# A change to a kernel

A Trainium2 kernel in Tile for eight cores. Each change is traced through the code before it is run; then its result is given, and at the end why.

## The inputs

From the reference program:

~~~python
D_MODEL = 1024
BATCH = 1
SEQ = 1024
DEPTH = 1
D_MIX = D_MODEL
CONV_WIDTH = D_MIX // 2
CONV_K = 3
RWKV_HEAD = 64
RWKV_WIDTH = D_MIX - CONV_WIDTH
RWKV_HEADS = RWKV_WIDTH // RWKV_HEAD
DECAY_LORA = max(32, int(round(1.8 * math.sqrt(RWKV_WIDTH) / 32)) * 32)
AAA_LORA = max(32, int(round(1.8 * math.sqrt(RWKV_WIDTH) / 32)) * 32)
GATE_LORA = max(32, int(round(0.6 * RWKV_WIDTH ** 0.8 / 32)) * 32)
RWKV_COLS = 3 * RWKV_WIDTH + DECAY_LORA + AAA_LORA + GATE_LORA
IN_COLS = 3 * CONV_WIDTH + RWKV_COLS
D_FF = 128 * ((8 * D_MODEL // 3 + 127) // 128)
MACARON_W = 0.5
NORM_EPS = 1e-6
GN_EPS = 64e-5
N_ADA = 9
kernel_name = "hybrid_conv_rwkv7_macaron_adaln"
_first_inputs = setup_float32
~~~

The reference program's inputs, by name, type and shape, before any split over the cores:

~~~text
x: bfloat16 [1, 1024, 1024]
c: bfloat16 [1, 1024]
w_ada: bfloat16 [1, 1024, 9216]
b_ada: bfloat16 [1, 9216]
ffn1_g_pre: bfloat16 [1, 1024]
ffn1_w1: bfloat16 [1, 1024, 2816]
ffn1_w3: bfloat16 [1, 1024, 2816]
ffn1_w2: bfloat16 [1, 2816, 1024]
ffn1_g_post: bfloat16 [1, 1024]
mix_g_pre: bfloat16 [1, 1024]
w_in: bfloat16 [1, 1024, 3232]
conv_w: bfloat16 [1, 3, 512]
mu_shift: bfloat16 [1, 1696]
w0: bfloat16 [1, 512]
w_up: bfloat16 [1, 32, 512]
a0: bfloat16 [1, 512]
a_up: bfloat16 [1, 32, 512]
g_up: bfloat16 [1, 96, 512]
k_k: bfloat16 [1, 512]
k_a: bfloat16 [1, 512]
r_k: bfloat16 [1, 8, 64]
ln_x_w: bfloat16 [1, 512]
ln_x_b: bfloat16 [1, 512]
w_out: bfloat16 [1, 1024, 1024]
mix_g_post: bfloat16 [1, 1024]
ffn2_g_pre: bfloat16 [1, 1024]
ffn2_w1: bfloat16 [1, 1024, 2816]
ffn2_w3: bfloat16 [1, 1024, 2816]
ffn2_w2: bfloat16 [1, 2816, 1024]
ffn2_g_post: bfloat16 [1, 1024]
~~~

## The kernel

This version passes the check below. Parts that the changes do not touch are left out, as marked.

~~~python
import math
import numpy as np
import concourse.bass as bass
from concourse import mybir
bf = mybir.dt.bfloat16
f32 = mybir.dt.float32
i32 = mybir.dt.int32
AF = mybir.ActivationFunctionType
OP = mybir.AluOpType
AX = mybir.AxisListType
RG = [list(range(8))]
KAPPA = math.exp(-0.5)
EPS = 1e-6
GN_EPS = 64e-5
# ... lines 15 to 17 left out
def input_shard_spec():
    M = ("core_a", "core_b", "hbm")
    last2 = (None, M)
    return {
        "c": last2,
        "w_ada": (None, M, None),
# ... lines 24 to 35 left out
        "w_up": (None, None, M),
        "a_up": (None, None, M),
        "g_up": (None, None, M),
    }
def _consts():
    s = np.arange(128)[:, None]
    t = np.arange(128)[None, :]
    ident = np.eye(128)
    ones = np.ones((128, 128))
    onesblk = (s // 64 == t // 64) * 1.0
    n16t = -1.0 * ((s < t) & (s // 16 == t // 16))
    c32t = 1.0 * ((s // 32 == t // 32) & (s // 16 < t // 16))
    c64t = 1.0 * ((s // 64 == t // 64) & (s // 32 < t // 32))
    kk = 1.0 * ((s < t) & (s // 64 == t // 64))
    rr = 1.0 * ((s <= t) & (s // 64 == t // 64))
# ... lines 51 to 79 stand in the diff
    out = outs[0]
    V, S, G, T = nc.vector, nc.scalar, nc.gpsimd, nc.tensor
    I = {k: v for k, v in ins.items()}
    cnp = _consts().astype(ml_dtypes.bfloat16)
    cdram = nc.inline_tensor(cnp, name="kconsts")
    smask_np = np.ones((128, 256), np.float32)
    smask_np[:, ::64] = 0.0
    mdram = nc.inline_tensor(smask_np, name="kscanmask")
    pid = nc.partition_id()
    with (
        tc.sbuf_pool(name="pc", bufs=1) as pc,
        tc.sbuf_pool(name="pw", bufs=1) as pw,
        tc.sbuf_pool(name="p1", bufs=1) as p1,
        tc.sbuf_pool(name="p2", bufs=2) as p2,
        tc.psum_pool(name="pup", bufs=2) as pup,
        tc.psum_pool(name="py", bufs=1) as py,
        tc.psum_pool(name="pch", bufs=1) as pch,
        tc.psum_pool(name="pmx", bufs=4) as pmx,
        tc.manual_schedule(engines=MANUAL),
    ):
        def gate(load, behind):
            tc.add_manual_dep(
                load.ins, behind.ins.name,
                mybir.DependencyInfo(mybir.DependencyClass.Sync, mybir.DependencyReason.DATA), reason="load order")
        cst = pc.tile([128, cnp.shape[1]], bf, name="cst")
# ... lines 105 to 141 stand in the diff
        m_n16t = cst[:, 384:512]
        m_n16 = cst[:, 512:640]
        m_c32t = cst[:, 640:768]
        m_c64t = cst[:, 768:896]
        m_kkr = cst[:, 896:1152]
# ... lines 147 to 207 stand in the diff
            dst = uT[:].rearrange("p k (r f) -> p k r f", r=8)
            with tc.collective(replica_groups=RG, shared_outs=[uT[:]], sems=1) as cc:
                (rv,) = cc.sems
                inc = cc.remote_dma_broadcast_einops(dst, u[:], remote_sem=rv, repeat="R p k f -> S p k R f")
                cc.wait_inc(rv, inc, acquire=[uT[:]])
            return uT
        th = pc.tile([128, 1], f32, name="c_th")
        cond = pc.tile([128, 1], bf, name="cond")
        S.activation(th[:], crow[:], AF.Tanh, scale=0.5)
        V.scalar_tensor_tensor(th[:], th[:], 1.0, crow[:], OP.add, OP.mult)
# ... lines 218 to 228 stand in the diff
            with tc.collective(replica_groups=RG, shared_outs=[every[:]], sems=1) as cc:
                (rv,) = cc.sems
                inc = cc.remote_dma_broadcast_einops(every[:], mine[:], remote_sem=rv, repeat="R p f -> S p R f")
                cc.wait_inc(rv, inc, acquire=[every[:]])
            return every
# ... lines 234 to 268 stand in the diff
        w_in = pc.tile([128, 8, 6, 64], bf, name="w_in")
        w_lo = pc.tile([128, 8, 160], bf, name="w_lo")
        PRr = pc.tile([16, 128], bf, name="PRr")
        G.memset(PRr[:], 0.0)
        PF = pc.tile([128, 32], f32, name="PF")
        wup = pc.tile([64, 64], bf, name="wup")
        gup = pc.tile([96, 64], bf, name="gup")
# ... lines 276 to 291 stand in the diff
                return PRr[a:b, :].rearrange("p (t c) -> p t c", t=2)
            plist = [I[n][0:1, :] for n in ("w0", "a0", "k_k", "k_a", "ln_x_w", "ln_x_b")] + [I["r_k"][0]]
            for i, ap in enumerate(plist):
                nc.sync.dma_start(out=row(i, i + 1), in_=two(ap))
            nc.sync.dma_start(out=row(7, 10), in_=two(I["conv_w"][0]))
            nc.sync.dma_start(out=row(10, 13), in_=two(I["mu_shift"][0][0:1536].rearrange("(i c) -> i c", i=3)[:, bass.ds(pid * 64, 64)]))
            nc.sync.dma_start(out=PRr[13:14, 0:64], in_=I["mu_shift"][0:1, 1536:1600])
            nc.sync.dma_start(out=PRr[14:15, 0:96], in_=I["mu_shift"][0:1, 1600:1696])
            nc.sync.dma_start(out=wup[0:32, :], in_=I["w_up"][0])
# ... lines 301 to 313 stand in the diff
            V.tensor_copy(PF[:, 0:16], pp[:])
            V.tensor_scalar(PF[:, 16:18], PF[:, 0:2], 0.5, None, OP.mult)
            V.tensor_scalar(PF[:, 18:19], PF[:, 3:4], 0.5, None, OP.mult)
            V.tensor_scalar(PF[:, 19:20], PF[:, 3:4], -0.5, 1.0, OP.mult, OP.add)
# ... lines 318 to 323 stand in the diff
            V.tensor_copy(H2, ada[:, 24:32])
            V.tensor_tensor(G2, ada[:, 40:48], vec[:, 96:104], OP.mult)
            V.scalar_tensor_tensor(S3, ada[:, 56:64], 1.0, vec[:, 104:112], OP.add, OP.mult)
            V.tensor_copy(H3, ada[:, 48:56])
            V.scalar_tensor_tensor(G3, ada[:, 64:72], 0.25, vec[:, 112:120], OP.mult, OP.mult)
        def bank_zero(ps, n):
            T.matmul(ps, zeros[:, 0:128], zeros[:, 0:n], start=True, stop=False, skip_group_check=True)
        def new_hid():
            hid = p2.tile([128, 3, 512], bf, name="hid")
            G.memset(hid[96:128, 2, :], 0.0)
            hidR = p2.tile([128, 3, 8, 64], bf, name="hidR")
            return hid, hidR
        def a2a_hid(hid, hidR, m0, m1):
            with tc.collective(replica_groups=RG, shared_outs=[hidR[:, m0:m1]], sems=1) as cc:
                (rv,) = cc.sems
                inc = cc.remote_dma_broadcast_einops(
                    hidR[:, m0:m1], hid[:, m0:m1, :].rearrange("p m (s f) -> p m s f", s=8), remote_sem=rv,
                    rearrange="R p m S f -> S p m R f")
                cc.wait_inc(rv, inc, acquire=[hidR[:, m0:m1]])
        def up(key, uT, hid, hidR, sends, on_first=None):
            w1, w3 = W[key]
            for m in range(3):
                mt = 128 if m < 2 else 96
                ps = []
                for w in (w1, w3):
                    p = pup.tile([128, 512], f32, name="pu", tag="up")
                    for k in range(8):
                        mm = T.matmul(p[:mt, :], w[:, k, 128 * m:128 * m + mt], uT[:, k, :], start=k == 0, stop=k == 7)
                        if on_first is not None:
                            on_first(mm)
                            on_first = None
# ... lines 355 to 360 stand in the diff
                        V.scalar_tensor_tensor(tg[:mt], tg[:mt], 1.0, p[:mt], OP.add, OP.mult)
                V.tensor_tensor(hid[:mt, m, :], tg[:mt], ps[1][:mt], OP.mult)
                for m0, m1 in sends:
                    if m1 == m + 1:
                        a2a_hid(hid, hidR, m0, m1)
        def down(key, hidR, yp, ms, zero):
            w2 = W[key + "_w2"]
            if zero:
                bank_zero(yp[:].rearrange("p k f -> p (k f)"), 512)
            for m in ms:
                mt = 128 if m < 2 else 96
                for r in range(8):
                    for k in range(8):
                        T.matmul(yp[:, k, :], w2[m][:mt, r, 128 * k:128 * k + 128], hidR[:mt, m, r, :], start=False,
# ... lines 375 to 377 left out
        for h in range(2):
            t = pc.tile([128, 2, 64], bf, name=f"lo_own{h}")
            G.memset(t[:], 0.0)
            lo_own.append(t)
        def lora_own(u, h):
            pl = pmx.tile([128, 2, 64], f32, name="pl", tag="mx")
            for k in range(8):
                T.matmul(pl[0:64, 0, :], w_lo[:, k, 0:64], u[:, k, :], start=k == 0, stop=k == 7)
            for k in range(8):
                T.matmul(pl[0:96, 1, :], w_lo[:, k, 64:160], u[:, k, :], start=k == 0, stop=k == 7)
            S.activation(lo_own[h][0:64, 0, :], pl[0:64, 0, :], AF.Copy)
            S.activation(lo_own[h][0:96, 1, :], pl[0:96, 1, :], AF.Copy)
            lg = p2.tile([128, 2, 512], bf, name="lg", tag="hidR")
            dst = lg[:].rearrange("p s (r f) -> p s r f", r=8)
            with tc.collective(replica_groups=RG, shared_outs=[lg[:]], sems=1) as cc:
                (rv,) = cc.sems
                inc = cc.remote_dma_broadcast_einops(dst, lo_own[h][:], remote_sem=rv, repeat="R p s f -> S p s R f")
                cc.wait_inc(rv, inc, acquire=[lg[:]])
            return lg
        state = {"S": None, "praw": None, "pr": None, "lt": None}
        done = set()
        def mixer(uT, lg, h):
# ... lines 400 to 406 stand in the diff
            pairs = ((3, RK[:, 0, :], 0, VP[:, 1, :]), (4, RK[:, 1, :], 2, CC[:, 0, :]), (5, VP[:, 0, :], 1, CC[:, 1, :]))
            for jr, dr, jc, dc in pairs:
                for q in range(2):
                    pr_, pc_ = (64, 0) if q == 0 else (0, 64)
                    for k in range(8):
                        rhs = uT[:, k, 256 * q:256 * q + 256]
                        T.matmul(dr[pr_:pr_ + 64], w_in[:, k, jr, :], rhs, start=k == 0, stop=k == 7)
                        T.matmul(dc[pc_:pc_ + 64], w_in[:, k, jc, :], rhs, start=k == 0, stop=k == 7)
                    yield 1.1, 0.0
            cpre = p1.tile([128, 256], bf, name="cpre")
            S.activation(cpre[:], VP[:, 1, :], AF.Copy)
            tmx = p1.tile([128, 3, 257], f32, name="tmx")
            for i, src in enumerate((RK[:, 0, :], RK[:, 1, :], VP[:, 0, :])):
                S.activation(tmx[:, i, 1:257], src, AF.Copy, scale=pf(10 + i))
            if h == 0:
                G.memset(tmx[64:128, :, 0:1], 0.0)
# ... lines 423 to 425 left out
            carry = p2.tile([128, 3, 1], f32, name="carry")
# ... lines 427 to 429 left out
            for i, src in enumerate((RK[:, 0, :], RK[:, 1, :], VP[:, 0, :])):
                V.scalar_tensor_tensor(mix[:, i, :], src, pf(20 + i), tmx[:, i, 0:256], OP.mult, OP.add)
            r_, k_, v_ = mix[:, 0, :], mix[:, 1, :], mix[:, 2, :]
            ymix = p2.tile([128, 512], bf, name="ymix")
            pr = p2.tile([128, 258], bf, name="pr")
            V.tensor_tensor(pr[:, 2:258], CC[:, 0, :], cpre[:], OP.mult)
            if h == 0:
                G.memset(pr[0:64, 0:2], 0.0)
# ... lines 438 to 449 left out
            ltc = p2.tile([128, 2, 1], f32, name="ltc")
            for s in range(2):
                lt = p1.tile([128, 513], f32, name="lt")
                if h == 0:
                    G.memset(lt[:, 0:1], 0.0)
                else:
                    V.tensor_copy(lt[:, 0:1], st["lt"][:, s, :])
                V.tensor_scalar(lt[:, 1:513], lg[:, s, :], pf(13 + s), None, OP.mult)
                V.scalar_tensor_tensor(lm[:, s, :], lg[:, s, :], pf(23 + s), lt[:, 0:512], OP.mult, OP.add)
                V.tensor_copy(ltc[:, s, :], lt[:, 512:513])
            st["lt"] = ltc
            S.activation(lm[0:32, 0, :], lm[0:32, 0, :], AF.Tanh)
            S.activation(lm[0:96, 1, :], lm[0:96, 1, :], AF.Tanh, scale=0.5)
            V.tensor_scalar(lm[0:96, 1, :], lm[0:96, 1, :], 1.0, None, OP.add)
            yield 0.0, 1.5
            zw = pmx.tile([128, 256], f32, name="zw", tag="mx")
            za = pmx.tile([128, 256], f32, name="za", tag="mx")
            zg = pmx.tile([128, 256], f32, name="zg", tag="mx")
            for q in range(2):
                o = 64 if q == 0 else 0
                cs = slice(256 * q, 256 * q + 256)
                T.matmul(zw[o:o + 64, :], wup[0:32, :], lm[0:32, 0, cs], start=True, stop=True)
                T.matmul(za[o:o + 64, :], wup[32:64, :], lm[32:64, 0, cs], start=True, stop=True)
                T.matmul(zg[o:o + 64, :], gup[:, :], lm[0:96, 1, cs], start=True, stop=True)
            thw = p1.tile([128, 256], f32, name="thw")
            S.activation(thw[:], zw[:], AF.Tanh, bias=pf(16), scale=0.5)
            tha = p1.tile([128, 256], bf, name="tha")
            S.activation(tha[:], za[:], AF.Tanh, bias=pf(17), scale=0.5)
            g_ = p2.tile([128, 256], bf, name="g_")
            S.activation(g_[:], zg[:], AF.Copy)
# ... lines 480 to 483 left out
            G.memset(ep[:, :, 0:1], 1.0)
            S.activation(ep[:, :, 1:65], cum[:].rearrange("p (n c) -> p n c", n=4), AF.Exp, scale=-0.5 * KAPPA)
            en = p1.tile([128, 256], bf, name="en")
            S.activation(en[:], cum[:], AF.Exp, scale=0.5 * KAPPA)
# ... lines 488 to 491 left out
            S.activation(sqk[:], k_, AF.Square, scale=pf(2))
            yield 0.0, 0.8
            pss = pmx.tile([128, 256], f32, name="pss", tag="mx")
            T.matmul(pss[:], onesblk, sqk[:], start=True, stop=True)
# ... lines 496 to 507 left out
            bt = p2.tile([128, 256], bf, name="bt")
            V.tensor_tensor(bt[:], aa[:], en[:], OP.mult)
            kt = p2.tile([128, 256], bf, name="kt")
            V.tensor_tensor(kt[:], k2[:], en[:], OP.mult)
            yield 0.0, 1.0
            ar = p2.tile([128, 2, 2, 128], bf, name="ar")
# ... lines 514 to 521 left out
            Db = ep[:, :, 64:65].to_broadcast([128, 4, 64])
# ... lines 523 to 526 left out
            dD = p2.tile([128, 4, 64], bf, name="dD")
            G.tensor_tensor(dD[:], identq.unsqueeze(1).to_broadcast([128, 4, 64]), Db, OP.mult)
# ... lines 529 to 531 left out
            pbs = pmx.tile([128, 256], f32, name="pbs", tag="mx")
            T.matmul(pbs[:], onesblk, rkb[:], start=True, stop=True)
            bon = p2.tile([128, 256], bf, name="bon")
            V.tensor_tensor(bon[:], pbs[:], v_, OP.mult)
            yield 0.2, 0.0
            pT = pmx.tile([128, 4, 2, 128], bf, name="pT", tag="mx")
            for j in range(2):
                js = slice(128 * j, 128 * j + 128)
                for x, src in enumerate((ar[:, j, 0, :], bh[:, js], kh[:, js], v_[:, js])):
                    T.transpose(pT[:, x, j, :], src, ident)
            RHS = p2.tile([128, 2, 2, 128], bf, name="RHS")
            S.activation(RHS[:, :, :, 0:64].rearrange("p q j c -> p j q c"), pT[:, 0].rearrange("p j (q c) -> p j q c", q=2), AF.Copy)
            Tm = p2.tile([128, 3, 2, 128], bf, name="Tm")
# ... lines 545 to 547 left out
            done.add(("prep", h))
            yield 0.7, 0.0
            yield seq("intra")
            raw = p1.tile([128, 4, 256], bf, name="raw")
            rawk = p1.tile([128, 4, 256], bf, name="rawk")
            X = p1.tile([128, 4, 128], bf, name="X0", tag="vX0")
            for qq in range(2):
                o = slice(64 * qq, 64 * qq + 64)
                P1 = pmx.tile([128, 2, 256], f32, name="P1", tag="mx")
                K1 = pmx.tile([128, 2, 256], f32, name="K1", tag="mx")
                A1 = pmx.tile([128, 2, 128], f32, name="A1", tag="mx")
                for j in range(2):
                    js = slice(128 * j, 128 * j + 128)
                    rhs = ar[o, j, :, :].rearrange("p x c -> p (x c)")
                    T.matmul(P1[:, j, :], bt[o, js], rhs, start=True, stop=True)
                    T.matmul(A1[:, j, :], ar[o, j, 0, :], bt[o, js], start=True, stop=True)
                    T.matmul(K1[:, j, :], kt[o, js], rhs, start=True, stop=True)
                S.activation(raw[:, 2 * qq:2 * qq + 2, :], P1[:], AF.Copy)
                S.activation(rawk[:, 2 * qq:2 * qq + 2, :], K1[:], AF.Copy)
                V.tensor_tensor(X[:, 2 * qq:2 * qq + 2, :], A1[:], m_n16.unsqueeze(1).to_broadcast([128, 2, 128]), OP.mult)
                yield 1.0, 1.0
            def m4(m):
                return m.unsqueeze(1).to_broadcast([128, 4, 128])
            XT = p1.tile([128, 4, 128], bf, name="XT0", tag="vXT0")
            V.tensor_tensor(XT[:], raw[:, :, 0:128], m4(m_n16t), OP.mult)
            M = p1.tile([128, 4, 128], bf, name="M0", tag="vM0")
            MT = p1.tile([128, 4, 128], bf, name="MT0", tag="vMT0")
            V.tensor_tensor(M[:], X[:], m4(ident), OP.add)
            V.tensor_tensor(MT[:], XT[:], m4(ident), OP.add)
            C32T = p1.tile([128, 4, 128], bf, name="C32T")
            C64T = p1.tile([128, 4, 128], bf, name="C64T")
            RBt = p2.tile([128, 4, 128], bf, name="RBt")
            V.tensor_tensor(C32T[:], raw[:, :, 0:128], m4(m_c32t), OP.mult)
            V.tensor_tensor(C64T[:], raw[:, :, 0:128], m4(m_c64t), OP.mult)
# ... lines 582 to 587 stand in the diff
                for b in range(4):
                    for i, (l, r) in enumerate(terms):
                        T.matmul(ps[:, b, :], l[:, b, :] if l is not ident else ident, r[:, b, :], start=i == 0, stop=i == len(terms) - 1)
                o = p1.tile([128, 4, 128], bf, name=name, tag="v" + name.rstrip("0123456789") + str(int(name[-1]) % 2))
                if eng is S:
                    S.activation(o[:], ps[:], AF.Copy, scale=1.0 if scale is None else scale)
                elif scale is None:
                    V.tensor_copy(o[:], ps[:])
                else:
                    V.tensor_scalar(o[:], ps[:], scale, None, OP.mult)
                return o
            for i in range(3):
                X2 = mm4([(XT, X)], f"X{i + 1}", V)
                X2T = mm4([(X, XT)], f"XT{i + 1}", S)
                yield 0.7, 1.0
                M2 = mm4([(ident, M), (X2T, M)], f"M{i + 1}", V)
                MT2 = mm4([(ident, MT), (X2, MT)], f"MT{i + 1}", S)
# ... lines 605 to 608 left out
            M2 = mm4([(ident, M), (MT, T1)], "M4", V)
            MT2 = mm4([(ident, MT), (T1, MT)], "MT4", S)
# ... lines 611 to 614 left out
            MT = mm4([(ident, MT), (T2, MT)], "MT5", V)
            pk = pmx.tile([128, 4, 64], f32, name="pk", tag="mx")
            for qq in range(2):
                for j in range(2):
                    b = 2 * qq + j
                    T.matmul(pk[:, b, :], KR[:, b, 0:128], tm(2, qq, j), start=True, stop=True)
# ... lines 621 to 623 left out
            ppq = pmx.tile([128, 4, 128], f32, name="ppq", tag="mx")
            for b in range(4):
                T.matmul(ppq[:, b, :], MT[:, b, :], RHS4[:, b, :], start=True, stop=True)
            nPQ = p1.tile([128, 4, 128], bf, name="nPQ")
            V.tensor_scalar(nPQ[:], ppq[:], -1.0, None, OP.mult)
            done.add(("intra", h))
            yield 0.3, 0.9
            yield seq("mixer")
            GT = p1.tile([128, 2, 2, 64], bf, name="GT")
            H = p1.tile([128, 2, 2, 64], bf, name="H")
            for e in range(2):
                pg = pmx.tile([128, 2, 2, 64], f32, name="pg", tag="mx")
                es = slice(64 * e, 64 * e + 64)
                for qq in range(2):
                    for j in range(2):
                        b = 2 * qq + j
                        o = slice(64 * qq, 64 * qq + 64)
                        T.matmul(pg[o, 0, j, :], nPQ[es, b, 0:64], tm(0, qq, j, es), start=True, stop=True)
                        oq = qq if not (e == 1 and j == 1) else 1 - qq
                        oo = slice(64 * oq, 64 * oq + 64)
                        T.matmul(pg[oo, 1, j, :], tm(1, qq, j, es), tm(2, qq, j, es), start=True, stop=False)
                        T.matmul(pg[oo, 1, j, :], tm(0, qq, j, es), nPQ[es, b, 64:128], start=False, stop=True)
                V.tensor_tensor(GT[:, :, e, :], pg[:, 0], dD[:].rearrange("p (j e) c -> p j e c", e=2)[:, :, e, :], OP.add)
                S.activation(H[:, :, e, :], pg[:, 1], AF.Copy)
            prt = pmx.tile([128, 2, 128], f32, name="prt", tag="mx")
            for qq in range(2):
                for j in range(2):
                    b = 2 * qq + j
                    T.matmul(prt[64 * qq:64 * qq + 64, j, :], nPQ[:, b, 0:64], RBt[:, b, :], start=True, stop=True)
# ... lines 653 to 656 left out
            if st["S"] is None:
                S0 = pc.tile([128, 64], bf, name="S_init")
                G.memset(S0[:], 0.0)
# ... lines 660 to 663 left out
            for qq in (1, 0):
                o = slice(64 * qq, 64 * qq + 64)
                pY = pmx.tile([128, 2, 64], f32, name="pY", tag="mx")
                bank_zero(pY[:].rearrange("p j c -> p (j c)"), 128)
                for j in range(2):
                    b = 2 * qq + j
                    T.matmul(pY[:, j, :], KR[:, b, 128:256], tm(2, qq, j), start=False, stop=False, skip_group_check=True)
                    T.matmul(pY[:, j, :], RBt[:, b, :], nPQ[:, b, 64:128], start=False, stop=False, skip_group_check=True)
                    for e in range(2):
                        n = (1 - qq) * 4 + j * 2 + e
                        T.matmul(pY[64 * e:64 * e + 64, j, :], RT[o, j, 64 * e:64 * e + 64], Sst[o, :], start=False, stop=True, skip_group_check=True)
                        oq = qq if not (e == 1 and j == 1) else 1 - qq
                        oo = slice(64 * oq, 64 * oq + 64)
                        T.matmul(ch[oo, n, :], GT[o, j, e, :], Sst[o, :], start=True, stop=True)
                        Sn = p2.tile([128, 64], bf, name=f"Sx{n}")
                        V.tensor_tensor(Sn[oo, :], ch[oo, n, :], H[oo, j, e, :], OP.add)
                        Sst = Sn
                        yield 0.2, 0.6
                V.tensor_reduce(sm[:, qq, :], pY[:], AX.X, OP.add)
                V.tensor_scalar(sm[:, qq, :], sm[:, qq, :], 1.0 / 64, None, OP.mult)
                V.tensor_tensor(ys[:, :, qq, :], pY[:], sm[:, qq, :].unsqueeze(2).to_broadcast([128, 2, 64]), OP.subtract)
            st["S"] = Sst
            ysq = p1.tile([128, 4, 64], f32, name="ysq")
            ys4 = ys[:].rearrange("p j q c -> p (j q) c")
# ... lines 688 to 694 stand in the diff
            yield 0.0, 3.5
            pyT = pmx.tile([128, 2, 128], bf, name="pyT", tag="mx")
            for j in range(2):
                T.transpose(pyT[:, j, :], yn[:, 2 * j:2 * j + 2, :].rearrange("p q c -> p (q c)"), ident)
            yield 0.2, 0.0
            oo_ = p1.tile([128, 256], bf, name="oo_")
            V.tensor_scalar(oo_[:], pyT[:].rearrange("p j c -> p (j c)"), pf(4), pf(5), OP.mult, OP.add)
            V.tensor_tensor(oo_[:], oo_[:], bon[:], OP.add)
            V.tensor_tensor(ymix[64:128, 0:256], oo_[64:128, :], g_[64:128, :], OP.mult)
            V.tensor_tensor(ymix[0:64, 256:512], oo_[0:64, :], g_[0:64, :], OP.mult)
            yR = p2.tile([128, 8, 64], bf, name="yR", tag="hid")
            with tc.collective(replica_groups=RG, shared_outs=[yR[:]], sems=1) as cc:
                (rv,) = cc.sems
                inc = cc.remote_dma_broadcast_einops(yR[:], ymix[:].rearrange("p (s f) -> p s f", s=8), remote_sem=rv, rearrange="R p S f -> S p R f")
                cc.wait_inc(rv, inc, acquire=[yR[:]])
            done.add(("mixer", h))
            yield 0.0, 6.0
            return yR
        def store(hn, h):
            hb = p2.tile([128, 8, 64], bf, name="u_own")
            V.tensor_copy(hb[:], hn[:])
            yield 0.0, 0.7
            pf_ = pmx.tile([64, 8, 128], bf, name="pf_", tag="mx")
            for k in range(8):
                T.transpose(pf_[:, k, :], hb[:, k, :], ident)
            fo = p1.tile([64, 1024], bf, name="fo", tag="raw" if h == 0 else "rawk")
            S.activation(fo[:], pf_[:].rearrange("p k c -> p (k c)"), AF.Copy)
            fe = pw.tile([64, 8, 1024], bf, name="fe", tag="x_sb" if h == 0 else "w2_0")
            with tc.collective(replica_groups=RG, shared_outs=[fe[:]], sems=1) as cc:
                (rv,) = cc.sems
                inc = cc.remote_dma_broadcast_einops(fe[:], fo[:], remote_sem=rv, repeat="R p f -> S p R f")
                cc.wait_inc(rv, inc, acquire=[fe[:]])
            nc.sync.dma_start(out=out[0, 512 * h:512 * h + 512, :].rearrange("(r p) c -> p r c", p=64), in_=fe[:])
            yield 0.3, 0.0
        lock = {"y": None}
        def take_y(h):
            yield lambda: lock["y"] is None
            lock["y"] = h
        def ffn(h, key, uT, sends, on_first=None):
# ... lines 734 to 758 stand in the diff
            h1 = yield from ph
# ... lines 760 to 765 stand in the diff
            yR = yield from mixer(uT, lg, h)
            yield from take_y(h)
            yp = py.tile([128, 8, 64], f32, name="yp", tag="y")
            for k in range(8):
                for r in range(8):
                    T.matmul(yp[:, k, :], W["w_out"][:, r, 128 * k:128 * k + 128], yR[:, r, :], start=r == 0, stop=r == 7)
                yield 0.28, 0.0
            ph = post(yp, h1, G2, 1.0, "h2")
            yield next(ph)
            lock["y"] = None
            h2 = yield from ph
            u = yield from pre(h2, S3, H3)
            uT = gather_u(u)
            yield 0.0, 5.0
            yp = yield from ffn(h, "ffn2", uT, ((0, 3),))
            ph = post(yp, h2, G3, 0.25, "h1")
            yield next(ph)
            lock["y"] = None
            h3 = yield from ph
            if h == 0:
                yield lambda: ("mixer", 1) in done
# ... lines 787 to 790 stand in the diff
~~~

## The check

Each version is built for the chip and then run in the instruction-level simulator with its race detector on. The run must end, and the outputs must be finite and agree with the reference within bounds. A version can fail by a data race, a semaphore race, a deadlock, NaN or inf, wrong values, a read of memory that it has not written, or a refusal by the build. The simulator fills memory that was never written with NaN and refuses most reads of bytes that still belong to an earlier tile. Tile gives a tile its slot at its first write; tiles of one tag take their slots in the order in which the code first writes them, while other ready work may be reordered; a deadlock over slots is found when the kernel is built. The race detector takes semaphore waits and drains, with what follows from them, as order. Queue order serves between TensorE's matmuls and transposes, except in the row-tile case below; on another engine it does not order a compute instruction's write after an earlier compute instruction's read, whatever the distance. It also counts as data races, when nothing orders them, two engines on one PSUM bank and 32-partition quadrant, reads included; two matmuls from different row tiles of one tiling mode into one bank and quadrant; and two Pool instructions in which different Q7 cores both read or both write the same 16 partitions, the cores being counted from each operand's start partition. A wait on an engine's compute instruction covers its earlier compute instructions. Most reads of SBUF or PSUM bytes last written under another tensor's name are refused, padding included.

## Change 1, to the kernel above

~~~diff
--- before.py
+++ after.py
@@ -51,29 +51,36 @@
     identq = np.concatenate([np.eye(64), np.eye(64)], 0)
     zeros = np.zeros((128, 512))
     return np.concatenate([ident, ones, onesblk, n16t, n16t.T, c32t, c64t, kk, rr, rr, identq, zeros], 1)
-def run_streams(gens):
-    clock = 0.0
+def run_streams(gens, loader, clk, last):
     live = [[g, 0.0, None] for g in gens]
-    while live:
-        able = [s for s in live if s[2] is None or s[2]()]
-        assert able, "streams wait for each other"
-        due = [s for s in able if s[1] <= clock]
-        if not due:
-            clock = min(s[1] for s in able)
-            continue
-        s = due[0]
+    ld = [loader, 0.0, None]
+    def advance(s):
         s[2] = None
         try:
             step = next(s[0])
         except StopIteration:
-            live.remove(s)
-            continue
+            return False
         if callable(step):
             s[2] = step
         else:
-            cost, wait = step
-            clock += cost
-            s[1] = clock + wait
+            clk[0] += step[0]
+            s[1] = clk[0] + step[1]
+        return True
+    while live:
+        while ld is not None and (ld[2] is None or ld[2]()) and ld[1] <= clk[0] and clk[0] >= last["quiet"]:
+            if not advance(ld):
+                ld = None
+        able = [s for s in live if s[2] is None or s[2]()]
+        due = [s for s in able if s[1] <= clk[0]]
+        if not due:
+            times = [s[1] for s in able]
+            if ld is not None and (ld[2] is None or ld[2]()):
+                times.append(max(ld[1], last["quiet"]))
+            assert times, "streams wait for each other"
+            clk[0] = max(clk[0], min(times))
+            continue
+        if not advance(due[0]):
+            live.remove(due[0])
 def kernel(tc, ins, outs):
     import ml_dtypes
     nc = tc.nc
@@ -105,37 +112,63 @@
         vrow = pc.tile([120, 128], bf, name="vrow")
         crow = pc.tile([128, 1], bf, name="crow")
         nc.scalar.dma_start(out=crow[:], in_=I["c"].rearrange("a p -> p a"))
-        wada = pw.tile([128, 9216], bf, name="wada", tag="w2_2")
-        nc.sync.dma_start(out=wada[:, 0:2048], in_=I["w_ada"][0][:, 0:2048])
         nc.scalar.dma_start(out=cst[:], in_=cdram[:, :])
+        wada0 = pw.tile([128, 2048], bf, name="wada0", tag="w2_2")
+        nc.sync.dma_start(out=wada0[:], in_=I["w_ada"][0][:, 0:2048])
         vlist = (("b_ada", 72), ("ffn1_g_pre", 8), ("ffn1_g_post", 8), ("mix_g_pre", 8),
                  ("mix_g_post", 8), ("ffn2_g_pre", 8), ("ffn2_g_post", 8))
         r0 = 0
+        vdma = []
         for nm, n in vlist:
-            nc.scalar.dma_start(out=vrow[r0:r0 + n, :], in_=I[nm][0].rearrange("(a b) -> a b", b=128))
+            vdma.append((vrow[r0:r0 + n, :], I[nm][0].rearrange("(a b) -> a b", b=128)))
             r0 += n
+        for o_, i_ in vdma[0:2]:
+            nc.sync.dma_start(out=o_, in_=i_)
+        G.memset(vrow[96:120, :], 0.0)
         xo = []
         for h in range(2):
             xh = p1.tile([64, 1024], bf, name=f"xo{h}", tag=("raw", "rawk")[h])
             nc.sync.dma_start(out=xh[:], in_=I["x"][0][bass.ds(pid * 64 + 512 * h, 64), :])
             xo.append(xh)
+        clk = [0.0]
+        def now():
+            return clk[0]
+        last = {"mm": None, "quiet": 0.0}
+        Wq = []
+        class Rec:
+            def matmul(self, *a, **k):
+                last["mm"] = nc.tensor.matmul(*a, **k)
+                return last["mm"]
+            def transpose(self, *a, **k):
+                return nc.tensor.transpose(*a, **k)
+        T = Rec()
+        def bulk(o, i):
+            d = nc.sync.dma_start(out=o, in_=i)
+            if last["mm"] is not None:
+                gate(d, last["mm"])
         def load_up(pre):
             w1 = pw.tile([128, 8, 352], bf, name="w1", tag="w1")
             w3 = pw.tile([128, 8, 352], bf, name="w3", tag="w3")
-            nc.sync.dma_start(out=w1[:], in_=I[pre + "_w1"][0].rearrange("(k p) c -> p k c", p=128))
-            nc.sync.dma_start(out=w3[:], in_=I[pre + "_w3"][0].rearrange("(k p) c -> p k c", p=128))
-            return w1, w3
-        def load_down(pre, m, behind=None):
+            W[pre] = (w1, w3)
+            for w, nm in ((w1, "_w1"), (w3, "_w3")):
+                v = I[pre + nm][0].rearrange("(k p) c -> p k c", p=128)
+                bulk(w[:, 0:4, :], v[:, 0:4, :])
+                yield 0.0, 1.15
+                bulk(w[:, 4:8, :], v[:, 4:8, :])
+                yield 0.0, 1.15
+        def load_down(pre, m):
             src = I[pre + "_w2"][0].rearrange("(r q) c -> q r c", q=352)
             mt = 128 if m < 2 else 96
             t = pw.tile([128, 8, 1024], bf, name=f"w2_{m}", tag=f"w2_{m}")
-            for hh in range(2):
-                d = nc.sync.dma_start(out=t[:mt, 4 * hh:4 * hh + 4, :], in_=src[128 * m:128 * m + mt, 4 * hh:4 * hh + 4, :])
-                if behind is not None:
-                    gate(d, behind)
-            return t
+            W.setdefault(pre + "_w2", []).append(t)
+            for hh in range(4):
+                bulk(t[:mt, 2 * hh:2 * hh + 2, :], src[128 * m:128 * m + mt, 2 * hh:2 * hh + 2, :])
+                yield 0.0, 1.7
         W = {}
-        W["ffn1"] = load_up("ffn1")
+        for _ in load_up("ffn1"):
+            pass
+        for o_, i_ in vdma[2:]:
+            nc.sync.dma_start(out=o_, in_=i_)
         ident = cst[:, 0:128]
         ones = cst[:, 128:256]
         onesblk = cst[:, 256:384]
@@ -147,61 +180,51 @@
         m_r = cst[:, 1152:1280]
         identq = cst[:, 1280:1344]
         zeros = cst[:, 1344:1344 + 512]
+        R3 = 64.0 / 9.0
         def rsqrt(x, shape, key):
             y = p2.tile(shape, f32, name="rs_y" + key)
             a = p2.tile(shape, f32, name="rs_a" + key)
             V.tensor_scalar(y[:].bitcast(i32), x.bitcast(i32), -0.5, MAGIC, OP.mult, OP.add)
-            for _ in range(2):
-                V.scalar_tensor_tensor(a[:], y[:], -0.5, y[:], OP.mult, OP.mult)
-                V.tensor_tensor(a[:], a[:], x, OP.mult)
-                V.scalar_tensor_tensor(y[:], a[:], 1.5, y[:], OP.add, OP.mult)
+            V.tensor_tensor(a[:], y[:], y[:], OP.mult)
+            V.tensor_tensor(a[:], a[:], x, OP.mult)
+            V.scalar_tensor_tensor(a[:], a[:], -10.0 / 3.0, a[:], OP.add, OP.mult)
+            V.scalar_tensor_tensor(y[:], a[:], 5.0, y[:], OP.add, OP.mult)
             return y
-        def sumsq(src, mul):
-            sq = p2.tile([128, 8, 64], bf, name="sq")
-            S.activation(sq[:], src, AF.Square)
-            ss = pmx.tile([128, 64], f32, name="ss", tag="mx")
+        def ones_sum(sq, mul, n=64):
+            ss = pmx.tile([128, n], f32, name="ss", tag="mx")
             for k in range(8):
                 T.matmul(ss[:], ones, sq[:, k, :], start=k == 0, stop=k == 7)
-            v = p2.tile([128, 64], f32, name="ssv")
-            V.tensor_scalar(v[:], ss[:], mul / 1024.0, EPS, OP.mult, OP.add)
-            return rsqrt(v[:], [128, 64], "m")
+            v = p2.tile([128, n], f32, name="ssv" + str(n))
+            V.tensor_scalar(v[:], ss[:], R3 * mul / 1024.0, R3 * EPS, OP.mult, OP.add)
+            return rsqrt(v[:], [128, n], "m" + str(n))
+        def bc(ap):
+            return ap.unsqueeze(2).to_broadcast([128, 8, 64])
+        def bt_(r):
+            return r.unsqueeze(1).to_broadcast([128, 8, 64])
         def post(yp, hprev, g, mul, name):
             sq = p2.tile([128, 8, 64], bf, name="sq")
             S.activation(sq[:], yp[:], AF.Square)
             t1 = p2.tile([128, 8, 64], f32, name="t1")
-            for k in range(8):
-                S.activation(t1[:, k, :], yp[:, k, :], AF.Copy, scale=g[:, k:k + 1])
-            yield 0.0, 0.9
-            ss = pmx.tile([128, 64], f32, name="ss", tag="mx")
-            for k in range(8):
-                T.matmul(ss[:], ones, sq[:, k, :], start=k == 0, stop=k == 7)
-            v = p2.tile([128, 64], f32, name="ssv")
-            V.tensor_scalar(v[:], ss[:], mul / 1024.0, EPS, OP.mult, OP.add)
-            r = rsqrt(v[:], [128, 64], "m")
-            V.tensor_tensor(t1[:], t1[:], r[:].unsqueeze(1).to_broadcast([128, 8, 64]), OP.mult)
+            V.tensor_tensor(t1[:], yp[:], bc(g), OP.mult)
+            yield 0.0, 0.7
+            r = ones_sum(sq, mul)
+            V.tensor_tensor(t1[:], t1[:], bt_(r[:]), OP.mult)
             hn = p2.tile([128, 8, 64], f32, name=name)
             V.tensor_tensor(hn[:], t1[:], hprev[:], OP.add)
-            yield 0.3, 2.4
+            yield 0.3, 2.9
             return hn
         def pre(hn, s, sh):
+            last["quiet"] = now() + 7.0
             sq = p2.tile([128, 8, 64], bf, name="sq")
             S.activation(sq[:], hn[:], AF.Square)
+            hs = p2.tile([128, 8, 64], f32, name="t1")
+            V.tensor_tensor(hs[:], hn[:], bc(s), OP.mult)
             yield 0.0, 0.7
-            ss = pmx.tile([128, 64], f32, name="ss", tag="mx")
-            for k in range(8):
-                T.matmul(ss[:], ones, sq[:, k, :], start=k == 0, stop=k == 7)
-            v = p2.tile([128, 64], f32, name="ssv")
-            V.tensor_scalar(v[:], ss[:], 1.0 / 1024.0, EPS, OP.mult, OP.add)
-            r = rsqrt(v[:], [128, 64], "m")
+            r = ones_sum(sq, 1.0)
             u = p2.tile([128, 8, 64], bf, name="u_own")
-            hs = p2.tile([128, 8, 64], f32, name="t1")
-            V.tensor_tensor(hs[:], hn[:], r[:].unsqueeze(1).to_broadcast([128, 8, 64]), OP.mult)
-            for k in range(8):
-                if k % 2 == 0:
-                    S.activation(u[:, k, :], hs[:, k, :], AF.Identity, scale=s[:, k:k + 1], bias=sh[:, k:k + 1])
-                else:
-                    V.tensor_scalar(u[:, k, :], hs[:, k, :], s[:, k:k + 1], sh[:, k:k + 1], OP.mult, OP.add)
-            yield 0.3, 2.6
+            V.tensor_tensor(hs[:], hs[:], bt_(r[:]), OP.mult)
+            V.tensor_tensor(u[:], hs[:], bc(sh), OP.add)
+            yield 0.3, 2.9
             return u
         def gather_u(u):
             uT = p2.tile([128, 8, 512], bf, name="uT")
@@ -218,11 +241,11 @@
         V.tensor_scalar(cond[:], th[:], 0.5, None, OP.mult)
         vec = pc.tile([128, 120], f32, name="vec")
         ada = pc.tile([128, 72], f32, name="ada")
-        def ada_send(b0, b1, key):
+        def ada_send(w, b0, b1, key):
             n = b1 - b0
             pa = pmx.tile([128, n], f32, name="pa" + key, tag="mx")
             for b in range(b0, b1):
-                T.matmul(pa[:, b - b0:b - b0 + 1], wada[:, 128 * b:128 * b + 128], cond[:], start=True, stop=True)
+                T.matmul(pa[:, b - b0:b - b0 + 1], w[:, 128 * (b - b0):128 * (b - b0) + 128], cond[:], start=True, stop=True)
             mine = pc.tile([128, n], f32, name="adam" + key)
             V.tensor_copy(mine[:], pa[:])
             every = p1.tile([128, 8, n], f32, name="adae" + key, tag="adae" if key == "0" else "lt")
@@ -234,35 +257,31 @@
         def ada_recv(every, b0, b1):
             V.tensor_reduce(ada[:, b0:b1], every[:].rearrange("p r f -> p f r"), AX.X, OP.add)
             V.tensor_tensor(ada[:, b0:b1], ada[:, b0:b1], vec[:, b0:b1], OP.add)
-        ev0 = ada_send(0, 16, "0")
-        pv = pmx.tile([128, 120], bf, name="pv", tag="mx")
-        T.transpose(pv[:], vrow[:], ident[0:120, 0:120])
-        V.tensor_copy(vec[:], pv[:])
+        ev0 = ada_send(wada0, 0, 16, "0")
+        pv = pmx.tile([128, 96], bf, name="pv", tag="mx")
+        T.transpose(pv[:], vrow[0:96, :], ident[0:96, 0:96])
+        V.tensor_copy(vec[:, 0:80], pv[:, 0:80])
         h0 = []
+        sq0 = p1.tile([128, 8, 2, 64], bf, name="sq0", tag="lt")
         for h in range(2):
             po = pmx.tile([128, 8, 64], bf, name="po", tag="mx")
             for k in range(8):
                 T.transpose(po[:, k, :], xo[h][:, 128 * k:128 * k + 128], ident[0:64, 0:64])
             hT = pc.tile([128, 8, 64], bf, name=f"h0_{h}")
+            S.activation(sq0[:, :, h, :], po[:], AF.Square)
             V.tensor_copy(hT[:], po[:])
             h0.append(hT)
-        hn0 = []
-        for h in range(2):
-            r = sumsq(h0[h][:], 1.0)
-            hs = p2.tile([128, 8, 64], f32, name="t1")
-            V.tensor_tensor(hs[:], h0[h][:], r[:].unsqueeze(1).to_broadcast([128, 8, 64]), OP.mult)
-            hn0.append(hs)
+        r0_ = ones_sum(sq0[:].rearrange("p k h f -> p k (h f)"), 1.0, 128)
         ada_recv(ev0, 0, 16)
         S1 = pc.tile([128, 8], f32, name="S1")
         V.scalar_tensor_tensor(S1[:], ada[:, 8:16], 1.0, vec[:, 72:80], OP.add, OP.mult)
         u1 = []
         for h in range(2):
             u = p2.tile([128, 8, 64], bf, name="u_own")
-            for k in range(8):
-                if k % 2 == 0:
-                    S.activation(u[:, k, :], hn0[h][:, k, :], AF.Identity, scale=S1[:, k:k + 1], bias=ada[:, k:k + 1])
-                else:
-                    V.tensor_scalar(u[:, k, :], hn0[h][:, k, :], S1[:, k:k + 1], ada[:, k:k + 1], OP.mult, OP.add)
+            hs = p2.tile([128, 8, 64], f32, name="t1")
+            V.tensor_tensor(hs[:], h0[h][:], bt_(r0_[:, 64 * h:64 * h + 64]), OP.mult)
+            V.tensor_tensor(hs[:], hs[:], bc(S1[:]), OP.mult)
+            V.tensor_tensor(u[:], hs[:], bc(ada[:, 0:8]), OP.add)
             u1.append(gather_u(u))
         gv = pc.tile([128, 64], f32, name="gv")
         G1, S2, H2, G2, S3, H3, G3 = (gv[:, 8 * i:8 * i + 8] for i in range(7))
@@ -276,16 +295,24 @@
         smask = pc.tile([128, 256], f32, name="smask")
         def pf(i):
             return PF[:, i:i + 1]
-        def later_loads(g0):
-            W["ffn1_w2"] = [load_down("ffn1", 0, g0)]
-            gate(nc.sync.dma_start(out=wada[:, 2048:9216], in_=I["w_ada"][0][:, 2048:9216]), g0)
-            W["ffn1_w2"].append(load_down("ffn1", 1))
-        def mixer_loads():
-            W["ffn1_w2"].append(load_down("ffn1", 2))
+        def loader():
+            yield lambda: now() > 1.0
+            yield from load_down("ffn1", 0)
+            yield from load_down("ffn1", 1)
+            wada1 = pw.tile([128, 7168], bf, name="wada1", tag="x_sb")
+            W["ada"] = wada1
+            for i in range(4):
+                bulk(wada1[:, 1792 * i:1792 * i + 1792], I["w_ada"][0][:, 2048 + 1792 * i:3840 + 1792 * i])
+                yield 0.0, 1.5
+            done.add("wada")
+            yield from load_down("ffn1", 2)
+            done.add("w2_1")
             wiv = I["w_in"][0].rearrange("(k p) c -> p k c", p=128)
-            nc.sync.dma_start(out=w_lo[:], in_=wiv[:, :, 3072:3232])
+            bulk(w_lo[:], wiv[:, :, 3072:3232])
+            yield 0.0, 1.8
             for j in (3, 0, 4, 2, 5, 1):
-                nc.sync.dma_start(out=w_in[:, :, j, :], in_=wiv[:, :, bass.ds(pid * 64 + 512 * j, 64)])
+                bulk(w_in[:, :, j, :], wiv[:, :, bass.ds(pid * 64 + 512 * j, 64)])
+                yield 0.0, 0.75
             def two(ap):
                 return ap.unsqueeze(1).to_broadcast([ap.shape[0], 2, 64])
             def row(a, b):
@@ -301,13 +328,22 @@
             nc.sync.dma_start(out=wup[32:64, :], in_=I["a_up"][0])
             nc.sync.dma_start(out=gup[:], in_=I["g_up"][0])
             nc.sync.dma_start(out=smask[:], in_=mdram[:, :])
+            done.add("params")
+            yield lambda: "ada1" in done
             w_out = pw.tile([128, 8, 1024], bf, name="w_out", tag="x_sb")
             W["w_out"] = w_out
             wov = I["w_out"][0].rearrange("(t r p) c -> t p r c", t=2, p=64)
             sel = pid // 4
             for q in range(2):
                 idx = sel if q == 0 else 1 - sel
-                nc.sync.dma_start(out=w_out[64 * q:64 * q + 64, :, :], in_=wov[bass.ds(idx, 1), :, :, :].squeeze(0))
+                for i in range(2):
+                    bulk(w_out[64 * q:64 * q + 64, 4 * i:4 * i + 4, :], wov[bass.ds(idx, 1), :, 4 * i:4 * i + 4, :].squeeze(0))
+                    yield 0.0, 1.7
+            yield lambda: ("ffn1_up", 0) in done and ("ffn1_up", 1) in done
+            yield from load_up("ffn2")
+            yield lambda: ("ffn1_down", 0) in done and ("ffn1_down", 1) in done
+            for m in range(3):
+                yield from load_down("ffn2", m)
         def params():
             pp = pmx.tile([128, 16], bf, name="pp", tag="mx")
             T.transpose(pp[:], PRr[:], ident[0:16, 0:16])
@@ -318,6 +354,9 @@
             V.tensor_scalar(PF[:, 20:25], PF[:, 10:15], -1.0, 1.0, OP.mult, OP.add)
             V.tensor_scalar(gup[:], gup[:], 0.5, None, OP.mult)
         def mod_vectors(ev1):
+            pv = pmx.tile([128, 120], bf, name="pv", tag="mx")
+            T.transpose(pv[:], vrow[:], ident[0:120, 0:120])
+            V.tensor_copy(vec[:, 80:120], pv[:, 80:120])
             ada_recv(ev1, 16, 72)
             V.scalar_tensor_tensor(G1, ada[:, 16:24], 0.25, vec[:, 80:88], OP.mult, OP.mult)
             V.scalar_tensor_tensor(S2, ada[:, 32:40], 1.0, vec[:, 88:96], OP.add, OP.mult)
@@ -355,6 +394,8 @@
                         if k % 2 == 1:
                             yield 0.55, 0.0
                     ps.append(p)
+                    if w is w1 and m == 2:
+                        last["quiet"] = now() + 7.0
                     if w is w1:
                         tg = p2.tile([128, 512], f32, name="tg", tag="t1")
                         S.activation(tg[:mt], p[:mt], AF.Tanh, scale=0.5)
@@ -400,7 +441,7 @@
             st = state
             def seq(name):
                 return lambda: h == 0 or (name, 0) in done
-            yield seq("prep")
+            yield seq("raw")
             RK = pmx.tile([128, 2, 256], f32, name="RK", tag="mx")
             VP = pmx.tile([128, 2, 256], f32, name="VP", tag="mx")
             CC = pmx.tile([128, 2, 256], f32, name="CC", tag="mx")
@@ -582,6 +623,7 @@
             V.tensor_tensor(RBt[:], raw[:, :, 128:256], m4(m_r), OP.mult)
             KR = p2.tile([128, 4, 256], bf, name="KR")
             V.tensor_tensor(KR[:], rawk[:], m_kkr.unsqueeze(1).to_broadcast([128, 4, 256]), OP.mult)
+            done.add(("raw", h))
             yield 0.0, 2.0
             def mm4(terms, name, eng, scale=None):
                 ps = pmx.tile([128, 4, 128], f32, name="pi", tag="mx")
@@ -688,7 +730,7 @@
             S.activation(ysq[:], ys4, AF.Square)
             vv = p1.tile([128, 4], f32, name="vv")
             V.tensor_reduce(vv[:], ysq[:], AX.X, OP.add)
-            V.tensor_scalar(vv[:], vv[:], 1.0 / 64, GN_EPS, OP.mult, OP.add)
+            V.tensor_scalar(vv[:], vv[:], R3 / 64, R3 * GN_EPS, OP.mult, OP.add)
             rs = rsqrt(vv[:], [128, 4], "g")
             yn = p1.tile([128, 4, 64], bf, name="yn")
             V.tensor_tensor(yn[:], ys4, rs[:].unsqueeze(2).to_broadcast([128, 4, 64]), OP.mult)
@@ -734,25 +776,21 @@
             hid, hidR = new_hid()
             yield from up(key, uT, hid, hidR, sends, on_first)
             done.add((key + "_up", h))
-            yield 0.0, 4.5
+            yield 0.0, 3.5
+            if key == "ffn1" and h == 0:
+                yield lambda: "wada" in done
+                ev1 = ada_send(W["ada"], 16, 72, "1")
+                done.add("ada1")
+                mod_vectors(ev1)
+                yield 1.5, 0.0
+            yield lambda: len(W.get(key + "_w2", ())) == 3 and (key != "ffn1" or "w2_1" in done)
             yield from take_y(h)
             yp = py.tile([128, 8, 64], f32, name="yp", tag="y")
             yield from down(key, hidR, yp, (0, 1, 2), True)
             done.add((key + "_down", h))
             return yp
         def stream(h):
-            if h == 0:
-                def on_first(mm):
-                    later_loads(mm)
-            else:
-                def on_first(mm):
-                    ev1 = ada_send(16, 72, "1")
-                    mixer_loads()
-                    mod_vectors(ev1)
-            yp = yield from ffn(h, "ffn1", u1[h], ((0, 3),), on_first)
-            if h == 1:
-                W["ffn2"] = load_up("ffn2")
-                W["ffn2_w2"] = [load_down("ffn2", m) for m in range(3)]
+            yp = yield from ffn(h, "ffn1", u1[h], ((0, 3),))
             ph = post(yp, h0[h], G1, 0.25, "h1")
             yield next(ph)
             lock["y"] = None
@@ -760,6 +798,7 @@
             u = yield from pre(h1, S2, H2)
             uT = gather_u(u)
             if h == 0:
+                yield lambda: "params" in done
                 params()
             lg = lora_own(u, h)
             yield 0.6, 5.0
@@ -787,4 +826,4 @@
             else:
                 yield lambda: ("ffn2_down", 0) in done
             yield from store(h3, h)
-        run_streams([stream(0), stream(1)])
+        run_streams([stream(0), stream(1)], loader(), clk, last)
~~~

### Trace

Step 1. Hunks in order.
- `run_streams`: a third generator `loader`, a shared clock `clk`, and `last["quiet"]`.
- Start: `wada` splits into `wada0` (tag `w2_2`) and later `wada1` (tag `x_sb`). `vrow` loads in two batches with a Pool memset of rows 96:120. `T` becomes `Rec`, `bulk` gates loads, and `load_up`/`load_down` become generators.
- `rsqrt`: one cubic step, inputs scaled by `R3`. `ones_sum` is new; `post` and `pre` use broadcast operands.
- `ada_send` takes `w`; `pv` is [128,96]; `sq0` takes tag `lt`; one joint sum covers both halves.
- `loader()`: all later weights, with flags `wada`, `w2_1`, `params`.
- `mod_vectors`: a second `pv`. `up`: sets `quiet`.
- `mixer`: first gate is `seq("raw")`, and the flag is added after `KR`. Group norm gets `R3`.
- `ffn`/`stream`: waits on flags replace `on_first`.

Step 2. Does the scheduler stall or spin? `advance` either sets a predicate or moves `clk[0]`. With nothing due, `clk[0] = max(clk[0], min(times))`, and `times` includes the loader at `max(ld[1], last["quiet"])`. A loader entry at or below the clock would already have advanced in the inner `while`. Stream 0 waits for `wada`, which the loader adds without waiting on any stream except `now() > 1.0`. The loader later waits for `ada1`, which stream 0 adds with no further loader need. No circle exists.

Step 3. `vrow` rows: `b_ada` 0:72, then 72:80, 80:88, 88:96, 96:104, 104:112, 112:120. The first batch fills 0:80. `T.transpose(pv[:], vrow[0:96, :], ident[0:96, 0:96])` also reads 80:96. Are they unwritten? `for o_, i_ in vdma[2:]:` is issued just after `load_up("ffn1")`, before that transpose, so 80:120 has its DMA under the same name. The memset at 96 is overwritten by those DMAs, an ordinary tracked write after write. `vec[:, 0:80]` serves `ada_recv(ev0, 0, 16)` and `S1` (72:80); 80:120 is written in `mod_vectors` before G1 to G3 read it.

Step 4. Ada indices: `w[:, 128 * (b - b0):...]`. For 0..15 the last slice is 1920:2048 of 2048 columns. For 16..71 the last is 7040:7168 of 7168. The four loads start at source columns 2048, 3840, 5632, 7424 and end at 9216. `done.add("wada")` follows the fourth. Fully written.

Step 5. Arithmetic of `rsqrt`. Let v = x'y². The lines give y(v² − 10v/3 + 5), which is 8/3 times the cubic step y(15 − 10v + 3v²)/8. With x' = (64/9)x, 1/sqrt(x') = (3/8)/sqrt(x), so the product is 1/sqrt(x). A 3.5 % seed error leaves about 1e-4. The scaled callers shown are `ones_sum` (`R3 * mul / 1024.0, R3 * EPS`) and group norm (`R3 / 64, R3 * GN_EPS`). Could a third caller sit after `pss`? Lines 496 to 507 are left out; nothing printed shows one, so this stays open and does not carry the verdict.

Step 6. Operands. `V.tensor_tensor(t1[:], yp[:], bc(g), OP.mult)` has one PSUM input and one SBUF input, within the Trainium skill's rule of at most one PSUM tensor input on VectorE. All SBUF pairs in the changed lines start at partition 0. ScalarE also reads `yp`, and ScalarE and VectorE both read `po`, each in one bank. Reads against reads do collide by the PSUM page of the Trainium skill, but Tile serializes a same-bank pair of two engines within a tensor. `sq0` merges to `p k (h f)`, 128 columns, and `ss` is 512 bytes in one bank.

Step 7. Slots of `lt`: `sq0` (2048 B), `adae1` (1792 B), `lt` (2052 B). `sq0` is last read by `ones_sum` in the prologue, and `adae1` is last read in `ada_recv` in the same step as its send. The mixer's `lt` comes after. Remote writers of `adae1` are held by the collective's `shared_outs`.
Slots of `x_sb`: `wada1`, `w_out` (after `ada1`, hence after all 56 matmuls), then `fe`. `fe` for h = 0 may be traced before stream 1's `w_out` matmuls; they need `yR` of h = 1, already sent before `("mixer", 1)` was added, and PSUM that stream 0 has released. They do not need `fe`, so this wait resolves.
Slots of `w2_2`: `wada0`, then `load_down("ffn1", 2)`, then `load_down("ffn2", 2)`; readers traced.

Step 8. Gated loads: `gate(d, last["mm"])` names a matmul already traced. Its predecessors are all earlier, and the old readers of each reused slot are traced: for the ffn2 loads by the flags `ffn1_up` and `ffn1_down` for both h, for `w_out` by `ada1`, and for `load_down("ffn1", 2)` because `wada0` is read in the prologue. No back edge. During `load_up("ffn1")`, `last["mm"]` is None.

Step 9. Can weights be read before the loader writes them? Stream 0 is first among the due and runs its up pass to about 13 µs, then stream 1 does the same. `quiet` holds the loader near 11 to 18 and 24 to 31, so `wada` lands somewhat after 30. Stream 0 then runs `mod_vectors` while the loader spends 4 × 1.7 on `w2_2`. `w2_1` comes after all quarters, so ffn1's down is safe, and stream 0 takes `y` first. `w_lo` is issued in the same advance that adds `w2_1`, so stream 1's `lora_own` is covered; `w_in` by `params`, and for h = 1 by `seq("raw")`.

Step 10. `W["w_out"]` and `W["ffn2"]` have no explicit wait. After `params` the loader needs about 6.8 µs for `w_out`, 4.6 for the up weights and 20.4 for the three downs, plus 7 µs pauses. Stream 0's mixer alone sums to more than 40 µs, and its ffn2 up adds 13. Last trip: `len(...) == 3` becomes true when the third tile is appended, three quarters early, yet by then the loader has finished by a wide margin. Order holds.

Step 11. PSUM `mx`, 4 slots. Stream 1's RK, VP, CC live across yields. `seq("raw")` keeps them from stream 0's P1, K1, A1, which need three at once. Afterwards stream 0 holds one (`pi`, `pY`) at a time: 3 + 1 = 4. When stream 1 reaches P1, K1, A1, stream 0 is past `intra` and holds at most `pY`.
Tag `t1`, 2 slots: `hs` in `pre` now lives across a yield, but each stream has one such tile (`tg`, `t1` or `hs`) at a time.

Step 12. Space: the 128-wide `ssv`, `rs_y`, `rs_a` add 3072 B, and `w2_2` shrinks from 18432 to 16384, so growth is about 1 KiB. The total cannot be formed.

Step 13. Weighing. No printed line yields a fault. The riskiest new access is the ffn2 down read guarded only by the list length, closed by the loader's lead during the mixer; next is `vrow` 80:96, closed by the `vdma[2:]` loop. The residual doubt is an unscaled `rsqrt` in unseen lines, which would give wrong values. The forecast is a pass.

Verdict before the run: it passes the check (chance of passing: 75 in 100).

### Result

The version passed the check.

## Why change 1 passed

A near version deadlocked:

~~~text
concourse.bass_interp.DeadlockException: Deadlock detected!
Tile K1_1350 (needed by I-1354, InstMatmult from kernel.py::140) is waiting for a slot of tag 'mx' of pool 'pmx' (bufs=4); all of that tag's slots are held by A1_1351, P1_1349, RK_1330, VP_1331.
If the tiles on a line above must be live at the same time, raise bufs= for their tag or give some of them another tag.
Core 0, ins I-1355, InstMatmult from kernel.py::140 deadlocked waiting for instruction I-1354, InstMatmult from kernel.py::140 to start in instruction I-1355
Core 0, ins I-1356, InstMatmult from kernel.py::140 deadlocked waiting for instruction I-1355, InstMatmult from kernel.py::140 to start in instruction I-1356
[cut]
~~~

From that version to this one:

~~~diff
--- before.py
+++ after.py
@@ -181,5 +181,5 @@
         identq = cst[:, 1280:1344]
         zeros = cst[:, 1344:1344 + 512]
-        R3 = 0.375 * 0.375
+        R3 = 64.0 / 9.0
         def rsqrt(x, shape, key):
             y = p2.tile(shape, f32, name="rs_y" + key)
@@ -442,5 +442,5 @@
             def seq(name):
                 return lambda: h == 0 or (name, 0) in done
-            yield seq("prep")
+            yield seq("raw")
             RK = pmx.tile([128, 2, 256], f32, name="RK", tag="mx")
             VP = pmx.tile([128, 2, 256], f32, name="VP", tag="mx")
@@ -624,4 +624,5 @@
             KR = p2.tile([128, 4, 256], bf, name="KR")
             V.tensor_tensor(KR[:], rawk[:], m_kkr.unsqueeze(1).to_broadcast([128, 4, 256]), OP.mult)
+            done.add(("raw", h))
             yield 0.0, 2.0
             def mm4(terms, name, eng, scale=None):
~~~

Tile's slot rule decides this, as the message shows: a tile of tag `mx` waits while other tiles hold all 4 slots of `pmx`. The fragile place is where the two streams' PSUM tiles meet in `mixer`.

In the near version the gate was `yield seq("prep")`. Stream 1 could write `RK` and `VP` once stream 0 had finished prep, before stream 0 had read out `P1`, `K1`, `A1` for both `qq`. The message lists the holders as A1_1351, P1_1349, RK_1330, VP_1331. It names no stream, but the printed code leaves one reading: a stream reads out its own `RK` and `VP` before it writes `P1`, and stream 1 writes `P1` only after `("intra", 0)`, so the first two belong to stream 0 and the last two to stream 1. The `R3` line that also differs changes only values, not slots.

In code order the matmuls write `P1`, then `A1`, then `K1`. The first matmul into K1_1350, I-1354, finds no slot. The matmuls behind it wait too: the `j = 1` writes of `P1` and `A1`, which come before their evacuation, and stream 1's remaining pairs, which come before `RK` and `VP` are read out.

Now `done.add(("raw", h))` stands after `raw`, `rawk` and `X` are filled for both `qq`, and `yield seq("raw")` holds stream 1 until then. Afterwards, in the printed lines, stream 0 keeps at most one `mx` tile across a yield, so 3 + 1 = 4 fits.

The starting kernel also had `seq("prep")`. Only the order that its cost clock gave the streams likely protected it.

On a chip. No chip run of this version is shown, and a pass in the simulator leaves that open.

The trace in hindsight. No step's conclusion proved false here, but two wordings are wrong. Step 2 says that `advance` "either sets a predicate or moves `clk[0]`": a step such as `yield 0.0, 1.15` leaves `clk[0]` where it is and moves only `s[1]`, and a finished generator does neither; there is still no spin, since the later `s[1]` takes the stream out of `due` and a finished one is removed. Step 11's "at most `pY`" leaves out `pyT`, which also stays live across a yield, but never beside `pY`, so its count holds. Step 11 decided the case: "`seq("raw")` keeps them from stream 0's P1, K1, A1, which need three at once", with the count 3 + 1 = 4. The near version's message shows the same tiles, `CC` aside, colliding without that gate.

Step 5 left open whether the left-out lines hold a further `rsqrt` caller; the pass settles that the values stay within the check's bounds. Step 11 leans on unseen readers of `CC` and `prt`, and steps 9 and 10 on clock estimates. The pass shows that this schedule builds, ends and reads no unwritten weights. Step 12 could not form the space total; the build accepted it.

To carry over. When interleaved streams share a PSUM tag, count the tiles that each holds across its yields, and check that the gate flag is set only after the other stream's several-tile step has been evacuated. A gate that worked under the old cost clock need not work under a new one.
